# A change to a kernel

A Trainium2 kernel in raw Bass. Each change is traced through the code before it is run; then its result is given, and at the end why.

## The inputs

From the reference program:

~~~python
D_MODEL = 1024
BATCH = 1
SEQ = 128
DEPTH = 1
DEC_BATCH = 1
DEC_SEQ = 512
PAST_LEN = 128
GRID_W = 64
POS_BASE = 10000.0
CONV_K = 5
GDN_HEADS = 8
GDN_DK = 128
GDN_DV = 128
GDN_CHUNK = 64
SSD_HEADS = 32
SSD_P = 64
SSD_INNER = SSD_HEADS * SSD_P
SSD_GROUPS = 4
SSD_N = 128
SSD_CHUNK = 128
N_GROUPS = 4
EXPERTS_PER_GROUP = 8
N_EXPERTS = N_GROUPS * EXPERTS_PER_GROUP
TOP_K_IN_GROUP = 2
D_EXPERT = 256
DT_MIN = 0.001
DT_MAX = 0.1
EPS = 1e-6
ALPHA = (2.0 * DEPTH) ** 0.25
IN_SPLITS = (2 * GDN_HEADS * GDN_DK + GDN_HEADS * GDN_DV, GDN_HEADS * GDN_DV, 2 * GDN_HEADS, 2 * GDN_HEADS,
             SSD_INNER + 2 * SSD_GROUPS * SSD_N, SSD_INNER, 2 * SSD_HEADS, 2 * D_MODEL)
IN_COLS = sum(IN_SPLITS)
kernel_name = "bidir_gdn_ssd_hiermoe_prefix_dit"
~~~

## The kernel

This version passes the check below. Parts that the changes do not touch are left out, as marked.

~~~python
from contextlib import ExitStack
import numpy as np
import concourse.bass as bass
from concourse import mybir
F32 = mybir.dt.float32
I32 = mybir.dt.int32
U32 = mybir.dt.uint32
ACT = mybir.ActivationFunctionType
ALU = mybir.AluOpType
AX = mybir.AxisListType
P = 128
SEQ, DEC = 128, 512
NT = (SEQ + DEC) // P
T = NT * P
D = 1024
# ... lines 16 to 28 left out
NX = 32
# ... lines 30 to 36 left out
(C_ID, C_LE, C_GE, C_GT, C_LT, C_ONE, C_N1F, C_N1B) = range(8)
# ... lines 38 to 58 left out
CAP = [P] * NBIG + [SLOT] * NMID + [QUART] * NSMALL + [SLOT] * NFIX
FIRST = [sum(CAP[:r]) for r in range(NX)]
NP = sum(CAP) // P
NMORE = (2 * T + NSMALL * (SLOT - QUART - 1)) // SLOT
NPLACE = NP * P + NMORE * SLOT
SIDES = [[(r, FIRST[r] - n * P) for r in range(NX) if FIRST[r] // P == n] for n in range(NP)]
# ... lines 65 to 72 left out
S_PLACE = S_ROW + NP
NCOL = S_ROW
# ... lines 75 to 77 left out
def small_constants():
# ... lines 79 to 81 left out
    last = np.concatenate([P * (1 + np.arange(NP)), np.arange(P)])
# ... lines 83 to 100 left out
class Steps:
    def __init__(self, eng, sem, base=0, held=False):
        self.eng, self.sem, self.base, self.n, self.held = eng, sem, base, 0, held
# ... lines 104 to 106 left out
    def wait(self, back=0):
        if self.held:
            hold(self.eng, self.sem, self.base + (self.n - back))
        else:
            self.eng.wait_ge(self.sem, self.base + (self.n - back))
    def link(self, ins):
        self.add(ins)
        self.wait()
def hold(eng, sem, value):
    value = eng.to_reg(value)
    eng.wait_ge(sem, 1)
    eng.wait_ge(sem, value)
def build(nc, x_prompt, x_sample, state_gdn, state_ssd, c, c_ctx, w_ada, b_ada, w_in, gdn_conv_w, gdn_conv_b,
          gdn_a_log, gdn_dt_bias, gdn_norm_w, w_gdn_out, ssd_conv_w, ssd_conv_b, ssd_a_log, ssd_dt_bias,
          ssd_d, ssd_norm_w, w_ssd_out, w_o, ln1_g, ln1_b, w_router_group, b_router_group,
          w_router_expert, b_router_expert, w_exp_gate, w_exp_up, w_exp_down, ln2_g, ln2_b,
          const, small, levels, pos, y_prompt, y_sample, new_gdn, new_ssd):
    top = ExitStack()
    def sb(name, shape, dt=F32, where=None):
        return (where or top).enter_context(nc.sbuf_tensor(name, shape, dt))
    before = []
    def stage(fn, *args):
        stack, taken = ExitStack(), []
        def sem(name):
            taken.append(stack.enter_context(nc.semaphore(name)))
            return taken[-1]
        fn(nc, sb, sem, *args)
        nums = sorted(one.num for one in taken)
        first = 0
        for n in range(1, len(nums) + 1):
            if n == len(nums) or nums[n] != nums[n - 1] + 1:
                nc.gpsimd.sem_clear(range(nums[first], nums[n - 1] + 1))
                first = n
        if before:
            before.pop().close()
        before.append(stack)
    sem = lambda name: top.enter_context(nc.semaphore(name))
    with top:
        bank = [top.enter_context(nc.psum_tensor(f"bank{i}", [P, 512], F32)) for i in range(8)]
        cst = sb("cst", [P, NC_, P])
        cols = sb("cols", [P, NCOL])
        half = sb("half", [P, 16])
        C = lambda n: cst[:, n, :]
        ada = nc.dram_tensor("ada", [2, 6 * D], F32, kind="Internal").ap()
        h2d = nc.dram_tensor("h2d", [2 * T, D], F32, kind="Internal").ap()
        lists = nc.dram_tensor("lists", [NPLACE, 1], F32, kind="Internal").ap()
        runs = nc.dram_tensor("runs", [NT, 2, SH, P], F32, kind="Internal").ap()
        gruns = nc.dram_tensor("gruns", [GH, 2, NT, P], F32, kind="Internal").ap()
        yd = nc.dram_tensor("yd", [2 * T, D], F32, kind="Internal").ap()
        mix_stack = ExitStack()
        with mix_stack:
# ... lines 158 to 161 left out
            with bulk:
# ... lines 163 to 170 left out
                with early:
# ... lines 172 to 174 left out
                    stage(condition, bank, cst, C, cols, hT, cT, modT, cwT, vecT, half, shared, first_in, x_prompt, x_sample, c, c_ctx, w_ada,
                              b_ada, gdn_conv_w, gdn_conv_b, gdn_norm_w, ssd_conv_w, ssd_conv_b, ssd_norm_w, const, small, pos,
                              w_in, gdn_a_log, gdn_dt_bias, ssd_a_log, ssd_dt_bias, ws, bias, alog)
                    stage(statistics, bank, cst, C, hT, ST, ws, bias, alog, shared, first_in, runs, rows_out, gruns, gates_out)
                yT = sb("yT", [P, SH * SP_ // P, T], F32, bulk)
                stage(ssd, bank, cst, C, hT, ST, cwT, vecT, half, shared, first_in, runs, rows_out, yT, w_in, ssd_d, state_ssd, new_ssd, kept)
                oT = sb("oT", [P, KD, T], F32, bulk)
                stage(deltanet, bank, cst, C, hT, ST, cwT, vecT, half, shared, gruns, gates_out, oT, levels, w_in, w_gdn_out, state_gdn, new_gdn, kept)
                wo = kept[:, :].rearrange("p (k n) -> p k n", k=KD)
                wo_in = [sem(f"wo_in{n}") for n in range(2)]
                stage(merge, bank, hT, oT, yT, ST, mT, shared, cT, ada, w_ada, b_ada, w_in, w_gdn_out, w_ssd_out, kept, wo, wo_in, w_o)
            x1d = nc.dram_tensor("x1d", [T, D], F32, kind="Internal").ap()
            tail = ExitStack()
            with tail:
                idx = sb("idx", [P, NP], U32, tail)
                slots = sb("slots", [P, NT, 2], U32, tail)
                wts = sb("wts", [P, NT, 2], F32, tail)
                more = sb("more", [P, NMORE + 1], U32, tail)
                order = sb("order", [P, NX], U32, tail)
# ... lines 194 to 199 stand in the diff
                sixth = sb("sixth", [P, EW], F32, tail)
                gu_at = lambda ap: ap.rearrange("p (a k f) -> p k a f", k=KD, a=2)
                dn_at = lambda ap: ap.rearrange("p (j n) -> p j n", n=D)
                GU = KD * 2 * FX
                wgu = [gu_at(ap) for ap in (ring[:, 0:GU], ring[:, EW:EW + GU], kept[:, 0:GU], beside[:, :], shared[:, 0:GU], sixth[:, 0:GU])]
                wdn = [dn_at(ap) for ap in (ring[:, GU:EW], ring[:, EW + GU:2 * EW], kept[:, GU:EW], kept[:, EW:2 * EW - GU], shared[:, GU:EW], sixth[:, GU:EW])]
                pt = beside[:, :].rearrange("p (t n) -> p t n", n=D)
                stage(route, bank, C, cols, small, xg, idxs, got, half, mT, ada, pos, x_prompt, x_sample, w_o, ln1_g, ln1_b, w_router_group,
                      b_router_group, w_router_expert, b_router_expert, h2d, x1d, lists, yd, idx, slots, wts, more, order, wgu, wdn, sixth, wo, wo_in, pt, w_exp_gate, w_exp_up, w_exp_down)
                x1 = shared[:, 0:NT * D].rearrange("p (t n) -> p t n", n=D)
# ... lines 210 to 218 stand in the diff
    NCH = 2 * D // 512
    LAST = KD - 2
    own = ExitStack()
    with own:
        S = lambda name, shape, dt=F32: sb(name, shape, dt, own)
# ... lines 224 to 249 left out
        with nc.Block() as block:
            @block.sync
            def _(sp):
# ... lines 253 to 268 left out
                for n, at in enumerate((O_XBC, O_XBC + P, O_XBC + 2 * P, O_XBC + 3 * P, O_XBC + SH * SP_, O_XBC + SH * SP_ + SG * SN)):
# ... lines 270 to 272 left out
            def _(act):
# ... lines 274 to 285 left out
                act.dma_start(cols[:, :], small[:, 0:NCOL]).then_inc(cols_in, 16)
# ... lines 287 to 300 left out
            def _(pool):
                pool.memset(half[:, :], -0.5).then_inc(half_ready, 1)
# ... lines 303 to 305 left out
                for t in range(NT):
                    pool.wait_ge(stats_ready, t + 1)
                    pool.tensor_tensor(out=rstd[:, t:t + 1], in0=ve[:, t:t + 1], in1=half[:, 0:1],
# ... lines 309 to 360 left out
            def _(pe):
                pe.wait_ge(const_in, 16)
                pe.wait_ge(c_silu, 1)
                pe.transpose(bank[1][:, 0:2 * KD], csil[:, :], cst[0:2 * KD, C_ID, 0:2 * KD]).then_inc(c_turned, 1)
# ... lines 365 to 370 left out
                def latent_turns(t):
                    pe.wait_ge(xn_ready, t + 1)
                    for k in range(LAST):
                        last = pe.transpose(bank[2 + k][:, (t - 1) * P:t * P], xn[:, t, k * P:(k + 1) * P], C(C_ID))
# ... lines 375 to 387 left out
                for a in range(2):
                    pe.transpose(bank[1][:, a * 120:(a + 1) * 120], cwrow[:, a, :], cst[0:120, C_ID, 0:120])
                pe.transpose(bank[1][:, 256:256 + 65], vrow[:, :], cst[0:65, C_ID, 0:65]).then_inc(rows_turned, 1)
# ... lines 391 to 393 left out
                for b in range(4):
                    last = pe.transpose(bank[1][:, b * P:(b + 1) * P], arow[:, b * P:(b + 1) * P], C(C_ID))
                last.then_inc(mods_turned, 1)
                for n, (k, freed) in enumerate(((KD - 2, h_dve), (KD - 1, h_act))):
                    pe.wait_ge(freed, 1)
                    for t in range(1, NT):
                        last = pe.transpose(bank[2 + n][:, (t - 1) * P:t * P], xn[:, t, k * P:(k + 1) * P], C(C_ID))
                    last.then_inc(late_turned, 1)
                for n, freed in enumerate((h_dve, h_act)):
                    pe.wait_ge(freed, 2)
                    for k in range(4):
                        last = pe.transpose(bank[4 + n][:, k * P:(k + 1) * P], xn[:, 0, (4 * n + k) * P:(4 * n + k + 1) * P], C(C_ID))
                    last.then_inc(late_turned, 1)
def statistics(nc, sb, sem, bank, cst, C, hT, ST, ws, bias, alog, shared, first_in, runs, rows_out, gruns, gates_out):
    own = ExitStack()
    with own:
        S = lambda name, shape, dt=F32: sb(name, shape, dt, own)
# ... lines 411 to 434 left out
        with nc.Block() as block:
            @block.tensor
            def _(pe):
# ... lines 438 to 450 left out
                for n, mask in enumerate((C_LE, C_GE, C_GT, C_LT, C_ONE)):
                    pe.matmul(bank[n][:, 0:NT * NST], C(mask), ST[:, 0, :, :].rearrange("p t n -> p (t n)"),
# ... lines 453 to 476 left out
            def _(act):
# ... lines 478 to 486 left out
                for n in range(5):
# ... lines 488 to 492 left out
                    kind, dr = 1 + n // 2, n % 2
# ... lines 494 to 546 left out
def deltanet(nc, sb, sem, bank, cst, C, hT, ST, cwT, vecT, half, shared, gruns, gates_out, oT, levels, w_in, w_gdn_out, state_gdn, new_gdn, kept):
    own = ExitStack()
    with own:
        S = lambda name, shape, dt=F32: sb(name, shape, dt, own)
# ... lines 551 to 616 left out
        with nc.Block() as block:
# ... lines 618 to 1065 left out
            def _(pool):
                TT = pool.tensor_tensor
                def roots(n, par, a):
                    pool.wait_ge(s["g_ssk" if a else "g_ssq"], n + 1)
                    TT(out=rn[:, par, a, :], in0=ssum[:, a, :], in1=half[:, 0:NT], op=ALU.pow).then_inc(s["g_rn"], 1)
# ... lines 1071 to 1119 left out
            def _(dve):
# ... lines 1121 to 1185 left out
                def add_one():
                    for g, (u0, m) in enumerate(GROUPS):
                        st.wait(2 - g)
                        TT(out=DT[:, u0:u0 + m, :], in0=D_[:, u0:u0 + m, :], in1=cst[:, C_ID:C_ID + 1, :].broadcast_to([P, m, P]), op=ALU.add).then_inc(s["g_D2"], 1)
# ... lines 1190 to 1193 left out
                def mask_X(h, l):
                    for g, (u0, m) in enumerate(GROUPS):
# ... lines 1196 to 1208 left out
                        else:
                            st.link(ins)
                            TT(out=X[:, u0:u0 + m, :], in0=X[:, u0:u0 + m, :], in1=cst[:, C_ID:C_ID + 1, :].broadcast_to([P, m, P]), op=ALU.add).then_inc(s["g_Xkept"], 1)
# ... lines 1212 to 1220 left out
                def gated(h):
                    dve.wait_ge(s["g_oturn"], h + 1)
                    STT(out=oT[:, bass.ds(h, 1), SEQ - P:4 * P], in0=bank[6][:, :].unsqueeze(1), scalar=vecT[:, 48:49], in1=zg[:, 0:4 * P].unsqueeze(1), op0=ALU.mult, op1=ALU.mult)
                    STT(out=oT[:, bass.ds(h, 1), 4 * P:T], in0=bank[7][:, P:2 * P].unsqueeze(1), scalar=vecT[:, 48:49], in1=zg[:, 4 * P:T].unsqueeze(1), op0=ALU.mult, op1=ALU.mult).then_inc(s["g_head"], 1)
# ... lines 1225 to 1327 left out
def ssd(nc, sb, sem, bank, cst, C, hT, ST, cwT, vecT, half, shared, first_in, runs, rows_out, yT, w_in, ssd_d, state_ssd, new_ssd, kept):
    own = ExitStack()
    with own:
        S = lambda name, shape, dt=F32: sb(name, shape, dt, own)
# ... lines 1332 to 1383 left out
        with nc.Block() as block:
# ... lines 1385 to 1681 left out
            def _(dve):
# ... lines 1683 to 1715 left out
                def decayed(g, t):
# ... lines 1717 to 1720 left out
                    TT(out=even, in0=even, in1=bank[CB][:, t % 2 * P:t % 2 * P + P].unsqueeze(1).broadcast_to([P, HG, P]), op=ALU.mult).then_inc(s["s_M"], 1)
# ... lines 1722 to 1734 left out
                def beyond(g, p):
                    dve.wait_ge(s["s_ykept"], 5 * g + p + 1)
                    for d, t in enumerate(CHAIN[p]):
                        TT(out=hv(tmp), in0=hv(bank[YOFF + d][:, :]), in1=cur[:, 1, t, d, :].unsqueeze(2).broadcast_to([P, HG, SP_]), op=ALU.mult).then_inc(s["s_yoffkept"], 1)
# ... lines 1739 to 1782 left out
def skip(pool, s, TT, g, t, ysum, xt, dg, hv):
    TT(out=hv(ysum[:, t, :]), in0=hv(xt[:, t, :]), in1=dg[:, :].unsqueeze(2).broadcast_to([P, HG, SP_]), op=ALU.mult).then_inc(s["s_dx"], 1)
def merge(nc, sb, sem, bank, hT, oT, yT, ST, mT, shared, cT, ada, w_ada, b_ada, w_in, w_gdn_out, w_ssd_out, kept, wo, wo_in, w_o):
    own = ExitStack()
    with own:
        S = lambda name, shape, dt=F32: sb(name, shape, dt, own)
# ... lines 1789 to 1820 left out
        aw_in, m_p, m_keep, m_sum, m_sum3, m_out, m_tanh = (sem("m_" + n) for n in ("aw", "p", "keep", "sum", "sum3", "out", "tanh"))
# ... lines 1822 to 1824 left out
        with nc.Block() as block:
# ... lines 1826 to 1917 left out
            def _(act):
                def keep(u, to, at, which):
# ... lines 1920 to 2001 left out
def route(nc, sb, sem, bank, C, cols, small, xg, idxs, got, half, mT, ada, pos, x_prompt, x_sample, w_o, ln1_g, ln1_b, w_router_group,
          b_router_group, w_router_expert, b_router_expert, h2d, x1d, lists, yd, idx, slots, wts, more, order, wgu, wdn, sixth, wo, wo_in, pt, w_exp_gate, w_exp_up, w_exp_down):
    own = ExitStack()
    with own:
        S = lambda name, shape, dt=F32: sb(name, shape, dt, own)
# ... lines 2007 to 2013 left out
        lg = sixth[:, NT * D:(NT + 1) * D]
        lb = S("lb", [P, D])
# ... lines 2016 to 2073 left out
        with nc.Block() as block:
            @block.sync
            def _(sp):
                sp.dma_start(x[:, 0, :], x_prompt[0]).then_inc(xp_in, 16)
                for cond in range(2):
                    sp.dma_start(g1[:, cond, :], rows(ada[cond, 2 * D:3 * D])).then_inc(row_in[cond], 16)
                    if cond == 0:
                        sp.dma_start(lg[:, :], rows(ln1_g[0])).then_inc(row_in[cond], 16)
                        sp.dma_start(lb[:, :], rows(ln1_b[0])).then_inc(row_in[cond], 16)
# ... lines 2083 to 2092 left out
                for e in range(2):
                    load_expert(sp, e, wgu[e], wdn[e], w_exp_gate, w_exp_up, w_exp_down, we_in)
                sp.wait_ge(nowhere_ready, 1)
                sp.dma_start(lists[NP * P:NPLACE, :].rearrange("(p n) a -> p (n a)", p=SLOT), nowhere[0:SLOT, 0:NMORE]).then_inc(z_out, 16)
                for t in range(NT):
# ... lines 2098 to 2100 left out
                    sp.dma_start(h2d[2 * t * P:2 * (t + 1) * P, :].rearrange("(p a) n -> p a n", a=2),
                                 h2[:, t % 2, :].unsqueeze(1).broadcast_to([P, 2, D])).then_inc(h2_out[t % 2], 16)
                    if t == NT - 1:
                        sp.wait_ge(mixed, NT)
                        sp.wait_ge(pos_used, 1)
                        for e in range(2, NFIX):
                            if e == NFIX - 1:
                                sp.wait_ge(x1_out, 16 * NT)
                            load_expert(sp, e, wgu[e], wdn[e], w_exp_gate, w_exp_up, w_exp_down, we_in)
# ... lines 2110 to 2127 left out
            def _(pe):
# ... lines 2129 to 2135 left out
                def router(t):
# ... lines 2137 to 2139 left out
                    for k in range(KD):
                        last = pe.transpose(bank[4 + k // 4][:, k % 4 * P:k % 4 * P + P], h2[:, t % 2, k * P:(k + 1) * P], C(C_ID))
# ... lines 2142 to 2157 left out
                for t in range(NT):
                    for e in range(t):
                        pe.matmul(bank[7][:, t * NX:(t + 1) * NX], C(C_ONE), both[:, e, :], start=(e == 0), stop=False)
                    pe.matmul(bank[7][:, t * NX:(t + 1) * NX], C(C_LT), both[:, t, :], start=(t == 0), stop=True)
                for t in range(NT):
                    last = pe.matmul(bank[7][:, NT * NX:(NT + 1) * NX], C(C_ONE), both[:, t, :], start=(t == 0), stop=(t == NT - 1))
                last.then_inc(counted, 1)
                pe.wait_ge(placed, 2)
                for a in range(2 * NT):
                    last = pe.matmul(bank[4][:, 0:NP], at_place[:, a, :], of_row[:, a, :], start=(a == 0), stop=(a == 2 * NT - 1))
                last.then_inc(listed, 1)
            @block.gpsimd
            def _(pool):
                pool.memset(nowhere, float(NOWHERE)).then_inc(nowhere_ready, 1)
                pool.memset(xg[:, :, :], 0.0).then_inc(xg_blank, 1)
                for t in range(NT):
                    for n in range(2):
                        pool.wait_ge(ve_ready, 2 * t + n + 1)
                        pool.tensor_tensor(out=rs[:, n, t:t + 1], in0=ve[:, n, t:t + 1], in1=half[:, 0:1], op=ALU.pow).then_inc(rs_ready, 1)
                pool.wait_ge(h2_out[0], 16 * 3)
                pool.wait_ge(h2_out[1], 16 * 2)
                for p in range(2):
                    pool.wait_ge(taken, 1)
                    pool.wait_ge(xg_blank, 1)
                    pool.indirect_dma_start(out=xg[:, p, :], out_offset=None, in_=h2d,
                                            in_offset=bass.IndirectOffsetOnAxis(ap=idx[:, LISTED[p]:LISTED[p] + 1], axis=0),
                                            bounds_check=2 * T - 1, oob_is_err=False).then_inc(got[p], 16)
            @block.vector
            def _(dve):
                st = Steps(dve, own_dve)
                TT, TS, STT = dve.tensor_tensor, dve.tensor_scalar, dve.scalar_tensor_tensor
                cst_one = C(C_ONE)[:, 0:NX]
# ... lines 2190 to 2204 left out
                for t in range(NT):
# ... lines 2206 to 2223 left out
                    norm(t, 0, lg[:, :], lb[:, :], x[:, t, :]).then_inc(x1_done, 1)
# ... lines 2225 to 2240 left out
                grp = cols[:, S_GRP:S_GRP + XG].unsqueeze(1).broadcast_to([P, NT, XG])
# ... lines 2242 to 2245 left out
                for t in range(NT):
                    ins = TT(out=lsel[:, t, :, :], in0=lo[:, t, XG:NR].rearrange("p (g e) -> p g e", g=XG),
                             in1=eq[:, t, :].unsqueeze(2).broadcast_to([P, XG, XE]), op=ALU.mult)
# ... lines 2249 to 2261 left out
                for n in range(2):
                    ins = TT(out=oh[:, n, :, :], in0=cols[:, S_E:S_E + NX].unsqueeze(1).broadcast_to([P, NT, NX]),
# ... lines 2264 to 2269 left out
                st.link(TS(out=wts[:, :, 0:1], in0=tex[:, :, :], scalar1=1.0, scalar2=2.0, op0=ALU.add, op1=ALU.mult))
                st.link(TT(out=wts[:, :, 0:1], in0=wts[:, :, 0:1], in1=gsum[:, :, :], op=ALU.mult))
                st.link(dve.reciprocal(wts[:, :, 0:1], wts[:, :, 0:1]))
                st.link(TT(out=wts[:, :, 1:2], in0=wts[:, :, 0:1], in1=tex[:, :, :], op=ALU.mult))
# ... lines 2274 to 2277 left out
                st.link(TT(out=key[:, :], in0=count, in1=cols[:, S_KEY:S_KEY + NX], op=ALU.add))
                st.link(TT(out=above, in0=key[:, :].unsqueeze(1).broadcast_to([P, NX, NX]), in1=key[:, :].unsqueeze(2).broadcast_to([P, NX, NX]), op=ALU.is_gt))
                st.link(dve.tensor_reduce(out=rk[:, :].unsqueeze(2), in_=above, axis=AX.X, op=ALU.add))
# ... lines 2281 to 2289 left out
                st.link(TT(out=steps[:, :, :], in0=far[:, :].unsqueeze(2).broadcast_to([P, NX, NSTEP]), in1=cols[:, S_STEP:S_STEP + NSTEP].unsqueeze(1).broadcast_to([P, NX, NSTEP]), op=ALU.is_gt))
                st.link(dve.tensor_reduce(out=nmore[:, :].unsqueeze(2), in_=steps[:, :, :], axis=AX.X, op=ALU.add))
                st.link(dve.tensor_tensor_scan(out=upto[:, :], data0=cst_one, data1=nmore[:, :], initial=0.0, op0=ALU.mult, op1=ALU.add))
                st.link(TT(out=far[:, :], in0=upto[:, :], in1=nmore[:, :], op=ALU.subtract))
                st.link(TS(out=far[:, :], in0=far[:, :], scalar1=float(SLOT), scalar2=float(NP * P), op0=ALU.mult, op1=ALU.add))
# ... lines 2295 to 2297 left out
                over_t = lambda one: one.unsqueeze(1).broadcast_to([P, NT, NX])
# ... lines 2299 to 2308 left out
                st.link(TT(out=over[:, :, :], in0=flat.unsqueeze(2).broadcast_to([P, 2 * NT, NP]), in1=ends[:, 0:NP].unsqueeze(1).broadcast_to([P, 2 * NT, NP]), op=ALU.is_ge))
                st.link(dve.tensor_reduce(out=rowf[:, :].unsqueeze(2), in_=over[:, :, :], axis=AX.X, op=ALU.add))
                st.link(STT(out=inrow[:, :], in0=rowf[:, :], scalar=-float(P), in1=flat, op0=ALU.mult, op1=ALU.add))
                TT(out=at_place, in0=ends[:, NP:NP + P].unsqueeze(1).broadcast_to([P, 2 * NT, P]),
                   in1=inrow[:, :].unsqueeze(2).broadcast_to([P, 2 * NT, P]), op=ALU.is_equal).then_inc(placed, 1)
                st.link(TT(out=of_row[:, :, :], in0=cols[:, S_E:S_E + NP].unsqueeze(1).broadcast_to([P, 2 * NT, NP]),
                           in1=rowf[:, :].unsqueeze(2).broadcast_to([P, 2 * NT, NP]), op=ALU.is_equal))
                pair = cols[:, S_PAIR:S_PAIR + 2 * NT].unsqueeze(2).broadcast_to([P, 2 * NT, NP])
                STT(out=of_row[:, :, :], in0=pair, scalar=1.0, in1=of_row[:, :, :], op0=ALU.add, op1=ALU.mult).then_inc(placed, 1)
                st.link(TT(out=later[:, :, :], in0=upto[:, :].unsqueeze(1).broadcast_to([P, NMORE, NX]),
                           in1=cols[:, S_MORE:S_MORE + NMORE].unsqueeze(2).broadcast_to([P, NMORE, NX]), op=ALU.is_le))
                st.link(dve.tensor_reduce(out=whose[:, 0:NMORE].unsqueeze(2), in_=later[:, :, :], axis=AX.X, op=ALU.add))
                st.link(dve.tensor_copy(whose[:, NMORE:NMORE + 1], upto[:, NX - 1:NX]))
                st.link(dve.tensor_copy(more[:, :], whose[:, :]))
                st.link(dve.tensor_copy(slots[:, :, :], slotf[:, :, :, 0].rearrange("p n t -> p t n")))
                st.link(TT(out=above, in0=rk[:, :].unsqueeze(1).broadcast_to([P, NX, NX]), in1=cols[:, S_E:S_E + NX].unsqueeze(2).broadcast_to([P, NX, NX]), op=ALU.is_equal))
                st.link(TT(out=above, in0=above, in1=cols[:, S_E:S_E + NX].unsqueeze(1).broadcast_to([P, NX, NX]), op=ALU.mult))
                dve.wait_ge(listed, 1)
                empty = spare[:, 0:NP]
                st.link(TS(out=empty, in0=bank[4][:, 0:NP], scalar1=0.0, scalar2=float(NOWHERE), op0=ALU.is_equal, op1=ALU.mult))
                STT(out=idx[:, :], in0=bank[4][:, 0:NP], scalar=-1.0, in1=empty, op0=ALU.add, op1=ALU.add).then_inc(taken, 1)
                st.link(dve.tensor_reduce(out=key[:, :].unsqueeze(2), in_=above, axis=AX.X, op=ALU.add))
                st.link(dve.tensor_copy(order[:, :], key[:, :]))
def load_expert(eng, e, wgu, wdn, w_exp_gate, w_exp_up, w_exp_down, signal):
# ... lines 2333 to 2339 stand in the diff
        S = lambda name, shape, dt=F32: sb(name, shape, dt, own)
        NF = FX // P
        NB = len(wgu)
        SEQ_ = [r for p in PASSES for r in p]
        PASS_OF = [n for n, p in enumerate(PASSES) for r in p]
        AT = []
        for n, p in enumerate(PASSES):
# ... lines 2347 to 2349 left out
        for n, p in enumerate(PASSES):
# ... lines 2351 to 2365 left out
        gdif = S("gdif", [P, D])
        gsel = S("gsel", [P, D])
        toks = S("toks", [P, NP + 1])
        prompt = S("prompt", [P, NP + 1])
        g2_in, own_dve, gsel_ready = sem("e_g2in"), sem("e_owndve"), sem("e_gsel")
# ... lines 2371 to 2377 stand in the diff
        def sides(p):
            return tuple((slice(o, o + CAP[r]), SLOT_OF[at]) for at, (r, o) in zip(AT[p], SIDES[LISTED[p]]))
        def turn_x(pe, par):
            for k in range(KD):
                last = pe.transpose(bank[k // 4][:, k % 4 * P:k % 4 * P + P], xg[:, par, k:D:KD], C(C_ID))
            return last
        def gate_up(pe, slot, parts):
            for k in range(KD):
                for at, w in parts:
                    last = pe.matmul(bank[2 + slot][at, :], xgT[:, slot, k, at], wgu[w][:, k, :, :], start=(k == 0), stop=(k == KD - 1))
            return last
        def turn_h(pe, slot):
            for j in range(NF):
                last = pe.transpose(bank[4][:, j * P:j * P + P], hid[:, slot, j:FX:NF], C(C_ID))
            return last
        def down(pe, parts):
            for h in range(2):
                for j in range(NF):
                    for at, w in parts:
                        last = pe.matmul(bank[5 + h][at, :], hidT[:, j, at], wdn[w][:, j, h * 512:(h + 1) * 512], start=(j == 0), stop=(j == NF - 1))
            return last
        with nc.Block() as block:
            @block.sync
            def _(sp):
                rows = lambda ap: ap.partition_broadcast(P)
                expert = lambda n: sp.value_load(order[0:1, SEQ_[n]:SEQ_[n] + 1], min_val=0, max_val=NX - 1)
                rows_of = lambda w, e: w[0, bass.ds(e, 1), :, :].rearrange("a d f -> (a d) f").rearrange("(p k) f -> p k f", p=P)
                def load_gu(n):
# ... lines 2406 to 2409 left out
                    sp.dma_start(wgu[SLOT_OF[n]][:, :, 0, :], one(w_exp_gate)).then_inc(gu_in[SLOT_OF[n]], 16)
                    sp.dma_start(wgu[SLOT_OF[n]][:, :, 1, :], one(w_exp_up)).then_inc(gu_in[SLOT_OF[n]], 16)
                def load_dn(n):
                    e = expert(n)
                    if FREED[n] is not None:
                        sp.wait_ge(dn_done, FREED[n] + 1)
# ... lines 2416 to 2421 stand in the diff
                    if a > 0:
                        load_dn(queue[a - 1])
                load_dn(queue[-1])
                sp.wait_ge(dn_done, LAST_IN[4] + 1)
                sp.dma_start(x1[:, :, :], x1d.rearrange("(t p) n -> p t n", p=P)).then_inc(rest_in, 16)
                sp.wait_ge(gu_done, LAST_IN[3] + 1)
                sp.dma_start(lg2[:, :], rows(ln2_g[0])).then_inc(rest_in, 16)
                sp.dma_start(lb2[:, :], rows(ln2_b[0])).then_inc(rest_in, 16)
                sp.wait_ge(rest_in, 48)
            @block.gpsimd
            def _(pool):
                def store(p):
                    pool.wait_ge(y_dve, 2 * p + 2)
                    pool.indirect_dma_start(out=yd, out_offset=bass.IndirectOffsetOnAxis(ap=idx[:, LISTED[p]:LISTED[p] + 1], axis=0),
                                            in_=ysb[:, p % 2, :], in_offset=None, bounds_check=2 * T - 1, oob_is_err=False).then_inc(y_out[p % 2], 16)
                for p in range(2, NP + 4):
                    if p < NP:
                        par = p % 2
                        pool.wait_ge(x_turned, p - 1)
                        pool.wait_ge(got[par], p // 2 * 16)
                        pool.indirect_dma_start(out=xg[:, par, :], out_offset=None, in_=h2d,
                                                in_offset=bass.IndirectOffsetOnAxis(ap=idx[:, LISTED[p]:LISTED[p] + 1], axis=0),
                                                bounds_check=2 * T - 1, oob_is_err=False).then_inc(got[par], 16)
                    if p >= 4:
                        store(p - 4)
                    if p == 3:
                        for t in range(NT):
                            for n in range(2):
                                pool.indirect_dma_start(out=lists, out_offset=bass.IndirectOffsetOnAxis(ap=slots[:, t, n:n + 1], axis=0),
                                                        in_=cols[:, S_PAIR + n * NT + t:S_PAIR + n * NT + t + 1], in_offset=None).then_inc(scattered, 16)
                pool.wait_ge(scattered, 16 * 2 * NT)
            @block.tensor
            def _(pe):
                def turn(p):
                    pe.wait_ge(got[p % 2], p // 2 * 16 + 16)
# ... lines 2457 to 2470 left out
                for p in range(NP):
                    if p + 1 < NP:
# ... lines 2473 to 2475 left out
                    if p + 2 < NP:
# ... lines 2477 to 2485 left out
            def _(act):
# ... lines 2487 to 2501 left out
                for p in range(NP):
                    if p + 1 < NP:
                        tanh(p + 1)
                    act.wait_ge(ht_turned, p + 1)
                    if p > 0:
                        act.wait_ge(dn_done, p)
# ... lines 2508 to 2515 stand in the diff
                    dve.wait_ge(th_ready, p + 1)
                    if p >= 2:
                        dve.wait_ge(ht_turned, p - 1)
                    if p > 0:
# ... lines 2520 to 2526 left out
                st.link(dve.tensor_copy(toks[:, 0:NP], idx[:, :]))
                st.link(dve.tensor_scalar(out=prompt[:, 0:NP], in0=toks[:, 0:NP], scalar1=float(2 * SEQ), scalar2=None, op0=ALU.is_lt))
                hidden(0)
                for p in range(NP):
                    if p + 1 < NP:
# ... lines 2532 to 2538 left out
                    if p >= 2:
                        dve.wait_ge(y_out[p % 2], p // 2 * 16)
                    for h in range(2):
                        dve.tensor_tensor(out=ysb[:, p % 2, h * 512:(h + 1) * 512], in0=bank[5 + h][:, :], in1=gsel[:, h * 512:(h + 1) * 512], op=ALU.mult).then_inc(y_dve, 1)
        (o_w, o_idx, o_int, o_x, o_xt, o_xk, o_gu, o_th, o_a, o_h, o_ht, o_hk, o_dn, o_y, o_out, o_p, o_g) = (
            sem("o_" + n) for n in ("w", "idx", "int", "x", "xt", "xk", "gu", "th", "a", "h", "ht", "hk", "dn", "y", "out", "p", "g"))
        def further(body):
            def run(eng):
                blocks = eng.value_load(more[0:1, NMORE:NMORE + 1], min_val=0, max_val=NMORE)
                with eng.If(blocks > 0):
                    with eng.Fori(0, blocks) as n:
                        body(eng, n, n * SLOT + NP * P)
            return run
        with nc.Block() as block:
            H = SLOT
            def sp_body(sp, n, at):
                e = sp.value_load(more[0:1, bass.ds(n, 1)], min_val=0, max_val=NX - 1)
# ... lines 2556 to 2562 stand in the diff
                pool.indirect_dma_start(out=xg[0:H, 0, :], out_offset=None, in_=h2d,
                                        in_offset=bass.IndirectOffsetOnAxis(ap=idxs[0:H, 0:1], axis=0), bounds_check=2 * T - 1, oob_is_err=False).then_inc(o_x, 16)
                hold(pool, o_y, 2 * n + 2)
                pool.indirect_dma_start(out=yd, out_offset=bass.IndirectOffsetOnAxis(ap=idxs[0:H, 0:1], axis=0),
                                        in_=ysb[0:H, 0, :], in_offset=None, bounds_check=2 * T - 1, oob_is_err=False).then_inc(o_out, 16)
# ... lines 2568 to 2588 left out
            def dve_body(dve, n, at):
# ... lines 2590 to 2592 left out
                dve.tensor_tensor(out=hid[0:H, 0, :], in0=eh[0:H, :], in1=bank[2][0:H, FX:2 * FX], op=ALU.mult).then_inc(o_h, 1)
                dve.wait_ge(o_idx, 16 * n + 16)
                dve.tensor_scalar(out=prompt[0:H, NP:NP + 1], in0=idf[0:H, :], scalar1=float(2 * SEQ), scalar2=None, op0=ALU.is_lt).then_inc(o_p, 1)
                dve.wait_ge(o_p, n + 1)
                dve.scalar_tensor_tensor(out=gsel[0:H, :], in0=gdif[0:H, :], scalar=prompt[0:H, NP:NP + 1], in1=g2[0:H, 1, :],
# ... lines 2598 to 2603 stand in the diff
            block.sync(further(sp_body))
            block.gpsimd(further(pool_body))
# ... lines 2606 to 2617 stand in the diff
        ve = S("cve", [P, NT])
        rs = S("crs", [P, NT])
        nb = S("cnb", [P, NT])
        got = [sem(f"c_got{t}") for t in range(NT)]
        keep_ready, weigh_ready, r_done, ve_ready, rs_ready, nb_ready, normed, weighed, out_ready, out_done, own_dve = (sem("c_" + n) for n in (
            "keep", "weigh", "r", "ve", "rs", "nb", "normed", "weighed", "ready", "out", "dve"))
# ... lines 2624 to 2631 stand in the diff
                    sp.dma_start(to, x1[:, t, :]).then_inc(out_done, 16)
                sp.wait_ge(out_done, 16 * NT)
            @block.tensor
            def _(pe):
# ... lines 2636 to 2642 stand in the diff
                pe.wait_ge(weigh_ready, 1)
                for t in range(NT):
                    if 2 <= t < 4:
                        residual(t)
                    if t == 4:
                        pe.wait_ge(normed, 1)
# ... lines 2649 to 2656 stand in the diff
                for t in range(NT):
                    act.wait_ge(nb_ready, t + 1)
                    for h in range(2):
                        last = act.activation(yg[:, t, 0, h * 512:(h + 1) * 512], bank[2 * (t % 4) + h][:, :], ACT.Identity, bias=nb[:, t:t + 1], scale=rs[:, t:t + 1])
                    last.then_inc(normed, 1)
            @block.gpsimd
            def _(pool):
                for t in range(NT):
                    pool.wait_ge(ve_ready, t + 1)
                    pool.tensor_tensor(out=rs[:, t:t + 1], in0=ve[:, t:t + 1], in1=half[:, 0:1], op=ALU.pow).then_inc(rs_ready, 1)
            @block.vector
            def _(dve):
# ... lines 2669 to 2676 stand in the diff
                    st.link(dve.bn_stats(bn[:, t, 1, :], bank[2 * (t % 4) + 1][:, :]))
                    st.link(dve.bn_aggr(mv[:, t, :], bn[:, t, :, :]))
                    TS(out=ve[:, t:t + 1], in0=mv[:, t, 1:2], scalar1=EPS, scalar2=None, op0=ALU.add).then_inc(ve_ready, 1)
                def shift(t):
                    dve.wait_ge(rs_ready, t + 1)
                    TS(out=nb[:, t:t + 1], in0=mv[:, t, 0:1], scalar1=rs[:, t:t + 1], scalar2=-1.0, op0=ALU.mult, op1=ALU.mult).then_inc(nb_ready, 1)
                def back(t):
                    a = yg[:, t, 0, :]
                    dve.wait_ge(normed, t + 1)
                    TT(out=a, in0=a, in1=lg[:, :], op=ALU.mult).then_inc(weighed, 1)
                    dve.wait_ge(weighed, t + 1)
                    TT(out=x1[:, t, :], in0=a, in1=lb[:, :], op=ALU.add).then_inc(out_ready, 1)
# ... lines 2689 to 2694 left out
_INS = ["x_prompt", "x_sample", "state_gdn", "state_ssd", "c", "c_ctx", "w_ada", "b_ada", "w_in", "gdn_conv_w",
        "gdn_conv_b", "gdn_a_log", "gdn_dt_bias", "gdn_norm_w", "w_gdn_out", "ssd_conv_w", "ssd_conv_b", "ssd_a_log",
        "ssd_dt_bias", "ssd_d", "ssd_norm_w", "w_ssd_out", "w_o", "ln1_g", "ln1_b", "w_router_group",
        "b_router_group", "w_router_expert", "b_router_expert", "w_exp_gate", "w_exp_up", "w_exp_down", "ln2_g",
        "ln2_b"]
_OUTS = [(1, SEQ, D), (1, DEC, D), (1, 1, 2, GH, P, P), (1, 1, 2, SH, SP_, SN)]
def kernel(**inputs):
# ... lines 2702 to 2710 left out
    for name, value in data:
        a = _np.ascontiguousarray(value)
        arrays[f"in_{name}_dram"] = a
        args.append(nc.dram_tensor(f"in_{name}_dram", a.shape, _mybir.dt.from_np(a.dtype), kind="ExternalInput").ap())
    for i, shape in enumerate(_OUTS):
        args.append(nc.dram_tensor(f"out_{i}_dram", shape, F32, kind="ExternalOutput").ap())
# ... lines 2717 to 2719 left out
~~~

## The check

Each version is built for the chip and then run in the instruction-level simulator with its race detector on. The run must end, and the outputs must be finite and agree with the reference within bounds. A version can fail by a data race, a semaphore race, a deadlock, NaN or inf, wrong values, a read of memory that it has not written, or a refusal by the build. The simulator fills memory that was never written with NaN and refuses most reads of bytes that still belong to an earlier tile. The race detector takes semaphore waits and drains, with what follows from them, as order. Queue order serves between TensorE's matmuls and transposes, except in the row-tile case below; on another engine it does not order a compute instruction's write after an earlier compute instruction's read, whatever the distance. It also counts as data races, when nothing orders them, two engines on one PSUM bank and 32-partition quadrant, reads included; two matmuls from different row tiles of one tiling mode into one bank and quadrant; and two Pool instructions in which different Q7 cores both read or both write the same 16 partitions, the cores being counted from each operand's start partition. A wait on an engine's compute instruction covers its earlier compute instructions. Most reads of SBUF or PSUM bytes last written under another tensor's name are refused, padding included.

## Change 1, to the kernel above

~~~diff
--- before.py
+++ after.py
@@ -194,6 +194,8 @@
                 xg = sb("xg", [P, 2, D], F32, tail)
                 idxs = sb("idxs", [P, 2], U32, tail)
                 got = [sem(f"e_got{n}") for n in range(2)]
+                y_out = [sem(f"e_yout{n}") for n in range(2)]
+                wd = nc.dram_tensor("wd", [2 * T, 1], F32, kind="Internal").ap()
                 EW = KD * 2 * FX + FX // P * D
                 ring = sb("ring", [P, 2 * EW], F32, tail)
                 beside = sb("beside", [P, KD * 2 * FX], F32, tail)
@@ -210,9 +212,9 @@
                 lg2 = beside[:, 0:D]
                 lb2 = beside[:, D:2 * D]
                 g2 = sb("g2", [P, 2, D], F32, tail)
-                stage(experts, bank, C, cols, slots, xg, idxs, got, idx, more, order, lists, h2d, yd, w_exp_gate, w_exp_up, w_exp_down, wgu, wdn,
+                stage(experts, bank, C, cols, slots, xg, idxs, got, y_out, wts, wd, idx, more, order, lists, h2d, yd, w_exp_gate, w_exp_up, w_exp_down, wgu, wdn,
                       x1, g2, lg2, lb2, x1d, ada, ln2_g, ln2_b)
-                stage(combine, bank, C, ring, half, wts, yd, x1, lg2, lb2, y_prompt, y_sample)
+                stage(combine, bank, C, ring, half, y_out, wts, yd, x1, lg2, lb2, y_prompt, y_sample)
 def condition(nc, sb, sem, bank, cst, C, cols, hT, cT, modT, cwT, vecT, half, shared, first_in, x_prompt, x_sample, c,
               c_ctx, w_ada, b_ada, gdn_conv_w, gdn_conv_b, gdn_norm_w, ssd_conv_w, ssd_conv_b, ssd_norm_w, const, small, pos,
               w_in, gdn_a_log, gdn_dt_bias, ssd_a_log, ssd_dt_bias, ws, bias, alog):
@@ -2333,7 +2335,7 @@
     for to, w in ((wgu[:, :, 0, :], w_exp_gate), (wgu[:, :, 1, :], w_exp_up), (wdn[:, :, :], w_exp_down)):
         one = w[0, bass.ds(e, 1), :, :].rearrange("a d f -> (a d) f")
         eng.dma_start(to, one.rearrange("(p k) f -> p k f", p=P)).then_inc(signal, 16)
-def experts(nc, sb, sem, bank, C, cols, slots, xg, idxs, got, idx, more, order, lists, h2d, yd, w_exp_gate, w_exp_up, w_exp_down, wgu, wdn,
+def experts(nc, sb, sem, bank, C, cols, slots, xg, idxs, got, y_out, wts, wd, idx, more, order, lists, h2d, yd, w_exp_gate, w_exp_up, w_exp_down, wgu, wdn,
             x1, g2, lg2, lb2, x1d, ada, ln2_g, ln2_b):
     own = ExitStack()
     with own:
@@ -2371,7 +2373,7 @@
         idf = S("idf", [P, 1])
         gu_in = [sem(f"e_guin{n}") for n in range(NB)]
         dn_in = [sem(f"e_dnin{n}") for n in range(NB)]
-        y_out = [sem("e_yout0"), sem("e_yout1")]
+        wd_out, wq_in = sem("e_wdout"), sem("e_wqin")
         (x_turned, x_kept, gu_done, th_ready, a_ready, hid_ready, ht_turned, ht_kept, dn_done, y_dve) = (sem("e_" + n) for n in ("xturned", "xkept", "gu", "th", "a", "hid", "htturned", "htkept", "dn",
                                                "ydve"))
         rest_in, scattered = sem("e_rest"), sem("e_scattered")
@@ -2416,6 +2418,7 @@
                     sp.dma_start(wdn[SLOT_OF[n]], rows_of(w_exp_down, e)).then_inc(dn_in[SLOT_OF[n]], 16)
                 for cond in range(2):
                     sp.dma_start(g2[:, cond, :], rows(ada[cond, 5 * D:6 * D])).then_inc(g2_in, 16)
+                sp.dma_start(wd.rearrange("(t p n) a -> p t (n a)", p=P, n=2), wts[:, :, :]).then_inc(wd_out, 16)
                 queue = sorted(LOADS)
                 for a, n in enumerate(queue):
                     load_gu(n)
@@ -2508,8 +2511,10 @@
                     act.copy(hidT[:, :, :], bank[4][:, 0:FX].rearrange("p (j n) -> p j n", n=P)).then_inc(ht_kept, 1)
                     if p + 2 < NP:
                         keep_x(p + 2)
-                for n, o in enumerate(y_out):
-                    act.wait_ge(o, (NP + 1 - n) // 2 * 16)
+                    if p == 2:
+                        act.wait_ge(wd_out, 16)
+                        act.dma_start(wts[:, :, :], wd.rearrange("(t j q) a -> q t (j a)", q=P, j=2), allow_slow_non_contiguous=True).then_inc(wq_in, 16)
+                act.wait_ge(wq_in, 16)
             @block.vector
             def _(dve):
                 def hidden(p):
@@ -2556,7 +2561,11 @@
                 load_expert(sp, e, wgu[0], wdn[0], w_exp_gate, w_exp_up, w_exp_down, o_w)
                 sp.dma_start(idf[0:H, :], lists[bass.ds(at, H), :]).then_inc(o_idx, 16)
                 hold(sp, o_y, 2 * n + 2)
+            def all_out(eng):
+                for n, o in enumerate(y_out):
+                    eng.wait_ge(o, (NP + 1 - n) // 2 * 16)
             def pool_body(pool, n, at):
+                all_out(pool)
                 hold(pool, o_idx, 16 * n + 16)
                 pool.tensor_copy(idxs[0:H, 0:1], idf[0:H, :]).then_inc(o_int, 1)
                 hold(pool, o_int, n + 1)
@@ -2598,6 +2607,7 @@
                                          op0=ALU.mult, op1=ALU.add).then_inc(o_g, 1)
                 dve.wait_ge(o_g, n + 1)
                 dve.wait_ge(o_dn, n + 1)
+                all_out(dve)
                 for h in range(2):
                     dve.tensor_tensor(out=ysb[0:H, 0, h * 512:(h + 1) * 512], in0=bank[5 + h][0:H, :], in1=gsel[0:H, h * 512:(h + 1) * 512], op=ALU.mult).then_inc(o_y, 1)
                 dve.wait_ge(o_y, 2 * n + 2)
@@ -2606,12 +2616,13 @@
             block.tensor(further(pe_body))
             block.scalar(further(act_body))
             block.vector(further(dve_body))
-def combine(nc, sb, sem, bank, C, ring, half, wts, yd, x1, lg, lb, y_prompt, y_sample):
+def combine(nc, sb, sem, bank, C, ring, half, y_out, wts, yd, x1, lg, lb, y_prompt, y_sample):
     own = ExitStack()
     with own:
         S = lambda name, shape, dt=F32: sb(name, shape, dt, own)
         yg = ring[:, 0:NT * 2 * D].rearrange("p (t a n) -> p t a n", t=NT, a=2)
-        weigh = S("weigh", [P, 2 * NT, P])
+        weigh = S("weigh", [P, NT, 2, P // 2])
+        fold = S("fold", [P, P // 2])
         keep = S("keep", [P, P])
         bn = S("cbn", [P, NT, 2, 6])
         mv = S("cmv", [P, NT, 2])
@@ -2624,8 +2635,10 @@
         with nc.Block() as block:
             @block.sync
             def _(sp):
+                for n, o in enumerate(y_out):
+                    sp.wait_ge(o, (NP + 1 - n) // 2 * 16)
                 for t in range(NT):
-                    sp.dma_start(yg[:, t, :, :], yd[2 * t * P:2 * (t + 1) * P, :].rearrange("(p a) n -> p a n", a=2)).then_inc(got[t], 16)
+                    sp.dma_start(yg[:, t, :, :], yd[2 * t * P:2 * (t + 1) * P, :].rearrange("(j q) n -> q j n", j=2)).then_inc(got[t], 16)
                 for t in range(NT):
                     sp.wait_ge(out_ready, t + 1)
                     to = y_prompt[0] if t == 0 else y_sample[0, (t - 1) * P:t * P, :]
@@ -2636,7 +2649,7 @@
                 at = lambda t, h: bank[2 * (t % 4) + h][:, :]
                 def residual(t):
                     for h in range(2):
-                        pe.matmul(at(t, h), keep[:, :], x1[:, t, h * 512:(h + 1) * 512], start=True, stop=False)
+                        pe.matmul(at(t, h), keep[:, :], x1[:, t, h * 512:(h + 1) * 512], start=True, stop=False, skip_group_check=True)
                 pe.wait_ge(keep_ready, 1)
                 residual(0)
                 residual(1)
@@ -2649,8 +2662,9 @@
                         residual(t)
                     pe.wait_ge(got[t], 16)
                     for h in range(2):
-                        for n in range(2):
-                            last = pe.matmul(at(t, h), weigh[:, 2 * t + n, :], yg[:, t, n, h * 512:(h + 1) * 512], start=False, stop=(n == 1))
+                        for j in range(2):
+                            last = pe.matmul(at(t, h)[j * (P // 2):(j + 1) * (P // 2), :], weigh[:, t, j, :], yg[:, t, j, h * 512:(h + 1) * 512],
+                                             start=False, stop=True, skip_group_check=True)
                     last.then_inc(r_done, 1)
             @block.scalar
             def _(act):
@@ -2669,8 +2683,9 @@
                 st = Steps(dve, own_dve)
                 TT, TS = dve.tensor_tensor, dve.tensor_scalar
                 TS(out=keep[:, :], in0=C(C_ID), scalar1=ALPHA, scalar2=None, op0=ALU.mult).then_inc(keep_ready, 1)
-                TT(out=weigh[:, :, :], in0=C(C_ID).unsqueeze(1).broadcast_to([P, 2 * NT, P]),
-                   in1=wts[:, :, :].rearrange("p t n -> p (t n)").unsqueeze(2).broadcast_to([P, 2 * NT, P]), op=ALU.mult).then_inc(weigh_ready, 1)
+                st.link(TT(out=fold[:, :], in0=C(C_ID)[:, 0:P:2], in1=C(C_ID)[:, 1:P:2], op=ALU.add))
+                TT(out=weigh[:, :, :, :].rearrange("p t j m -> p (t j) m"), in0=fold[:, :].unsqueeze(1).broadcast_to([P, 2 * NT, P // 2]),
+                   in1=wts[:, :, :].rearrange("p t n -> p (t n)").unsqueeze(2).broadcast_to([P, 2 * NT, P // 2]), op=ALU.mult).then_inc(weigh_ready, 1)
                 def front(t):
                     dve.wait_ge(r_done, t + 1)
                     dve.bn_stats(bn[:, t, 0, :], bank[2 * (t % 4)][:, :])
~~~

### Trace

1. The diff, hunk by hunk.
- Tail: adds `y_out` (two semaphores) beside `got` and adds DRAM `wd` [1280,1].
- Call sites and the `experts` signature: pass `y_out`, `wts`, `wd`.
- `experts` semaphores: the local `y_out` goes, `wd_out` and `wq_in` come.
- SP: one DMA `wts` -> `wd`.
- ACT: the two final `y_out` waits go. At `p == 2` a DMA `wd` -> `wts` comes, with a final wait on `wq_in`.
- Further blocks: `all_out` on Pool before the index copy, and on Vector before `ysb` is written.
- `combine`: `weigh` becomes [P,5,2,64] and `fold` [P,64] is new. SP waits on `y_out`, and `yg` is loaded as "(j q) n -> q j n". The residual matmul skips the group check. The combine matmuls write 64-partition halves. Vector builds `fold`.

2. Index mapping through `wd`. The write `"(t p n) a -> p t (n a)"` gives wd[256t+2p+n] = wts[p,t,n]. The read `"(t j q) a -> q t (j a)"` gives new wts[q,t,j] = wd[256t+128j+q]. With 128j+q = 2p+n, p = 64j+q//2 and n = q%2. First trip t=0, q=0, j=0: p=0, n=0. Middle, t=2, q=77, j=0: offset 589 = 512+77, so p=38, n=1. Last, t=4, q=127, j=1: offset 1279, so p=127, n=1. Each stays inside the 1280 rows.

3. Expert rows. The old load put yd[256t+2p+a] in partition p. The new one puts yd[256t+128j+q] in yg[q,t,j], the same row as wts[q,t,j]. The innermost run is 1024 floats.

4. Does `fold` pair rows rightly? `C(C_ID)[:, 0:P:2]` plus `[:, 1:P:2]` gives fold[q,m] = 1 exactly for q//2 == m. weigh[q,t,j,m] is that times wts[q,t,j]. The half-j product at column m sums q=2m and q=2m+1, which are n=0 and n=1 of token 64j+m. The output slice `[j * (P // 2):(j + 1) * (P // 2), :]` lands on partition 64j+m. The values match the old sum.

5. Shapes on Vector. `weigh` viewed as "p (t j) m" is [P,10,64]. `fold` broadcasts to [P,10,64], and `wts` as [P,10] broadcasts to the same. All operands are SBUF fp32 from partition 0, so they share a quadrant. `fold` is linked through `own_dve` before `weigh` reads it. Later waits in `st` are relative to its count, so one more step shifts them consistently.

6. PSUM accumulation. `residual(t)` writes all 128 partitions of a bank with `start=True`, which sets the bits on four quadrants. The halves follow with `start=False`: half 0 touches quadrants 0-1 and half 1 touches quadrants 2-3, each adding once. The Trainium skill's PSUM page says a matmul without `first_mm` adds where the bit is set; no later start intervenes before the readers. Bank numbers at t=4 return to 0 and 1, behind `pe.wait_ge(normed, 1)`.

7. Could the halves conflict as tiles? Both have K=128 starting at partition 0, hence one row tile, with column positions 0 and 64. Queue order between TensorE instructions suffices there. `last.then_inc(r_done, 1)` sits on h=1, j=1, and earlier matmuls finish before it. Output at partition 64 with 64 columns is at an allowed tile start.

8. The group flags: both halves say `stop=True` on a group begun by a wider matmul. `skip_group_check=True` stands on residual and halves alike. Stop itself has no effect on the chip.

9. Round trip of `wts`. SP issues its read after the `g2` loads, with no wait ahead of it in the shown lines. The old values come from `route`, an earlier stage. ACT at p=2 runs `act.wait_ge(wd_out, 16)` before its DMA, so `wd` has landed and the read of `wts` is finished. `act.wait_ge(wq_in, 16)` ends ACT's part of the block, and Vector reads the new `wts` only in `combine`. No shown line of `experts` reads `wts` otherwise.

10. Can ACT stall at p=2? SP's DMA depends on nothing ACT does later, so there is no cycle. NP is not printed numerically, but Pool's scatter at `p == 3` and the gathers from 2 agree with a list longer than three. The strided element read carries `allow_slow_non_contiguous=True`. The trailing group `(j a)` has j step 128 and a of size one, so it can be one [128,2] dimension; builder handling of this is the small residual doubt.

11. Removed ACT waits: what did they cover? The stores read `ysb` and `idx` and write `yd`. Readers of `yd` in `combine` sit behind SP's two waits. Counts: store p increments `y_out[p % 2]`, so even gets (NP+1)//2 times 16 and odd NP//2 times 16, equal to `(NP + 1 - n) // 2 * 16`. Only the full total is awaited, so no partial completion can satisfy it.

12. Further blocks. Vector overwrites `ysb[0:H, 0, ...]` after `all_out(dve)`. Pool's new scatter into `yd` follows `all_out(pool)`. Other shown writes go to `xg`, `idxs`, `prompt`, `gsel`; none is a store's source or its index. With zero blocks the bodies are skipped, and SP in `combine` still waits.

13. Semaphore clearing. `stage` clears only `taken`. `y_out` now comes from the top-level `sem`, like `got`, so no clear meets in-flight stores and `combine` can still wait on it. `wd_out` and `wq_in` are both at full value, waited on by ACT, before the clear. Two more semaphores in all is little growth.

14. Reuse of experts' SBUF: may a late store still read `ysb` while `combine` writes tensors at the same addresses? Experts' `own` closes, and in `combine` Vector writes `keep`, `fold` and `weigh` without any `y_out` wait. This is the serious suspicion. Combine's own tensors are 2560 + 256 + 512 + 240 + 40 + 60 bytes, about 3.7 KB with some padding. `ysb` sits in unprinted lines 2351 to 2365, together with `xgT`, `hid`, `hidT` and the tanh buffer. `xgT` alone is 2·8·128·4 = 8192 bytes, enough to cover all of combine's tensors if it precedes `ysb`. The printed lines do not settle the order, so no overlap is shown.

15. The larger reused region, `ring`, is written by SP's `yg` loads behind the `y_out` waits, and it holds expert weights whose readers ended in the block. `lg2`, `lb2` and `x1` wait on `rest_in` as before. `idx` lives in `tail` and is not rewritten.

16. Weighing: the arithmetic, accumulation bits and round trip all close. The riskiest access is the store against later use of `yd` and `ysb`. For `yd` it is closed by SP's `sp.wait_ge(o, (NP + 1 - n) // 2 * 16)`, and for the further blocks by `all_out`. The address overlap of step 14 and the `(j a)` grouping remain as lesser risks. The forecast is a pass.

Verdict before the run: it passes the check (chance of passing: 75 in 100).

### Result

The version passed the check. It also gave the right result on a Trainium2 chip.

## Why change 1 passed

A near version was refused by the build:

~~~text
ValueError: Your last dimension for wd ap.ap=[[1, 128], [128, 10]] isn't contiguous! This results in O(n) DMAs for 1 element each. Fix or silence with `dma_start(..., allow_slow_non_contiguous=True)` or `with nc.allow_non_contiguous_dma(reason=...)`, which add [1, 1] padding
  line 215, in build: stage(experts, bank, C, cols, slots, xg, idxs, got, y_out, wts, wd, idx, more, order, lists, h2d, yd, w_exp_gate, w_exp_up, w_exp_down, wgu, wdn,
  line 133, in stage: fn(nc, sb, sem, *args)
  line 2488, in experts: @block.scalar
  line 2516, in _: act.dma_start(wts[:, :, :], wd.rearrange("(t j q) a -> q t (j a)", q=P, j=2)).then_inc(wq_in, 16)
~~~

From that version to this one:

~~~diff
--- before.py
+++ after.py
@@ -2514,5 +2514,5 @@
                     if p == 2:
                         act.wait_ge(wd_out, 16)
-                        act.dma_start(wts[:, :, :], wd.rearrange("(t j q) a -> q t (j a)", q=P, j=2)).then_inc(wq_in, 16)
+                        act.dma_start(wts[:, :, :], wd.rearrange("(t j q) a -> q t (j a)", q=P, j=2), allow_slow_non_contiguous=True).then_inc(wq_in, 16)
                 act.wait_ge(wq_in, 16)
             @block.vector
~~~

The easiest place to break was the tie between a token's two expert rows and its two weights. SP writes `wd[256t+2p+n] = wts[p,t,n]`. ACT reads element 256t+128j+q back into `wts[q,t,j]`, and `"(j q) n -> q j n"` loads row 256t+128j+q of `yd` into `yg[q,t,j]`. `fold` is 1 where q//2 == m, so each half matmul adds rows 2m and 2m+1 into partition 64j+m. ACT's `wd_out` wait orders the write-back after SP's read.

The scatters into `yd` are now awaited later. SP waits for `(NP + 1 - n) // 2 * 16` before loading it, and `all_out` guards Pool's further scatter and Vector's write of `ysb`. `y_out` is taken outside the stage, so its clear does not touch it.

For PSUM the Trainium skill states the rule: a matmul without `first_mm` adds where the bit is set. `residual` sets the bits on all four quadrants, and each half then adds once.

The near version differs only by `allow_slow_non_contiguous=True`. Its message gives the rule of the builder for a raw Bass kernel like this one: a DMA pattern whose last dimension is not contiguous, here `[[1, 128], [128, 10]]`, is refused unless it is explicitly allowed.

The trace in hindsight. The forecast was right. Steps 2 to 6 decided it, with steps 11 to 13 for the later waits; their indices, counts and quadrants recount correctly. No step's conclusion is false, but step 12's list of the other shown writes is incomplete: the printed further bodies also write `hid`, `idf`, `wgu[0]` and `wdn[0]`. None of these is a store's source or index either.

Step 10 named the flag but left the grouping "(j a)" as a doubt. The near message shows t and j merged into `[128, 10]`, and the pass shows that the flagged form is accepted.

Step 14 rested on left-out lines: the 8192 bytes for `xgT` assume an unprinted shape, and the place of `ysb` is not shown. Its total for the tensors of `combine`, 3668 bytes, is correct. The simulator pass shows no race reported there; the printed lines still do not say what the addresses are. Step 10 also inferred that NP is above three.

To carry over. When a change permutes rows through DRAM, carry one index through the write, the read-back, the row load and the folding matrix, and check that a DMA with a strided last dimension is explicitly allowed. When completion waits move to a later stage, check each later reader or overwriter for the full count, and that the semaphore outlives the stage's clear.
